# A change to a kernel

A Trainium2 kernel in Tile for eight cores. Each change is traced through the code before it is run; then its result is given, and at the end why.

## The inputs

From the reference program:

~~~python
D_MODEL = 1024
BATCH = 1
SEQ = 128
DEPTH = 2
DEC_BATCH = 1
DEC_SEQ = 128
PAST_LEN = 128
GRID_W = 64
N_EVEN = (DEPTH + 1) // 2
N_ODD = DEPTH // 2
POOL_WINDOWS = (2, 4, 8, 16)
POOL_GROUPS = 4
POOL_GROUP_DIM = D_MODEL // 8
POOL_DIM = POOL_GROUPS * POOL_GROUP_DIM
HEAD_DIM = 64
N_Q_HEADS = (D_MODEL // 2) // HEAD_DIM
N_KV_HEADS = 2
Q_PER_KV = N_Q_HEADS // N_KV_HEADS
Q_DIM = N_Q_HEADS * HEAD_DIM
KV_DIM = N_KV_HEADS * HEAD_DIM
ATTN_WINDOW = 128
ATTN_BLOCK = 128
ATTN_SCALE = HEAD_DIM ** -0.5
ROPE_BASE = 10000.0
ROPE_AXIS_DIM = HEAD_DIM // 2
IN_AB = POOL_DIM + Q_DIM + 2 * KV_DIM
MIX_AB = POOL_DIM + Q_DIM
CONV_DIM = D_MODEL
CONV_WIDTH = 31
N_GROUPS = 4
EXPERTS_PER_GROUP = 4
N_EXPERTS = N_GROUPS * EXPERTS_PER_GROUP
TOP_K_IN_GROUP = 2
EXPERT_HIDDEN = D_MODEL // 2
EPS = 1e-6
NEG_BIG = -1e30
kernel_name = "hybrid_pool_swa_conformer_hmoe_dit_step"
~~~

The reference program's inputs, by name, type and shape, before any split over the cores:

~~~text
x_prompt: bfloat16 [1, 128, 1024]
x_sample: bfloat16 [1, 128, 1024]
cache_k: bfloat16 [1, 1, 128, 2, 64]
cache_v: bfloat16 [1, 1, 128, 2, 64]
c: bfloat16 [1, 1024]
c_ctx: bfloat16 [1024]
w_ada: bfloat16 [2, 1024, 6144]
b_ada: bfloat16 [2, 6144]
norm_mix_g: bfloat16 [2, 1024]
norm_ffn_g: bfloat16 [2, 1024]
w_in_ab: bfloat16 [1, 1024, 1280]
pool_w: bfloat16 [1, 4, 128, 128]
pool_scale: bfloat16 [1, 512]
attn_sink: bfloat16 [1, 8]
w_out_ab: bfloat16 [1, 1024, 1024]
conv_w1: bfloat16 [1, 1024, 2048]
conv_b1: bfloat16 [1, 2048]
conv_dw: bfloat16 [1, 31, 1024]
conv_dw_b: bfloat16 [1, 1024]
conv_ln_g: bfloat16 [1, 1024]
conv_ln_b: bfloat16 [1, 1024]
conv_w2: bfloat16 [1, 1024, 1024]
conv_b2: bfloat16 [1, 1024]
router_grp: bfloat16 [2, 1024, 4]
router_exp: bfloat16 [2, 4, 1024, 4]
moe_w1: bfloat16 [2, 16, 1024, 512]
moe_w3: bfloat16 [2, 16, 1024, 512]
moe_w2: bfloat16 [2, 16, 512, 1024]
final_g: bfloat16 [1024]
~~~

## The kernel

This version passes the check below.

~~~python
import numpy as np
import ml_dtypes
from concourse import mybir
import concourse.bass as bass
BF = mybir.dt.bfloat16
F32 = mybir.dt.float32
I32 = mybir.dt.int32
A = mybir.AluOpType
AF = mybir.ActivationFunctionType
AX = mybir.AxisListType
ALL = ("core_a", "core_b", "hbm")
EPS = 1e-6
C = 64
def input_shard_spec():
    return {
        "c": (None, ALL),
        "c_ctx": (ALL,),
        "w_ada": (None, ALL, None),
        "cache_k": (None, None, None, "core_a", None),
        "cache_v": (None, None, None, "core_a", None),
        "pool_w": (None, ("core_a", "core_b"), None, "hbm"),
        "pool_scale": (None, ALL),
        "attn_sink": (None, ALL),
        "conv_dw": (None, None, ALL),
        "conv_dw_b": (None, ALL),
        "moe_w1": (None, ALL, None, None),
        "moe_w3": (None, ALL, None, None),
        "moe_w2": (None, ALL, None, None),
    }
def _tables():
    n = np.arange(128)
    inv = 10000.0 ** (-np.arange(0, 32, 2, dtype=np.float32) / np.float32(32))
    def tab(p):
        ang = p[:, None].astype(np.float32) * inv[None, :].astype(np.float32)
        ang = np.concatenate([ang, ang], axis=-1)
        return np.cos(ang), np.sin(ang)
    cr, sr = tab(n // 64)
    cc, sc = tab(n % 64)
    cos = np.concatenate([cr, cc], axis=-1).T
    sin = np.concatenate([sr, sc], axis=-1).T
    f = np.zeros((128, 256), np.float32)
    f[:, 0:128] = np.concatenate([cos * 0.125, cos], 0)
    f[:, 128:256] = np.concatenate([sin * 0.125, sin], 0)
    b = np.zeros((128, 512), np.float32)
    b[:, 0:128] = np.eye(128)
    b[:, 128:256] = (n[:, None] < n[None, :]) - 1000.0 * np.eye(128)
    b[:, 256:512] = np.arange(256)[None, :]
    m = np.zeros((4, 128, 128), np.float32)
    for g, w in enumerate((2, 4, 8, 16)):
        lo = w // 2
        hi = w - lo - 1
        for t in range(128):
            s, e = max(t - lo, 0), min(t + hi + 1, 128)
            m[g, s:e, t] = 1.0 / (e - s)
            m[g, t, t] -= 1.0
    return f, b.astype(ml_dtypes.bfloat16), m.astype(ml_dtypes.bfloat16)
def kernel(tc, ins, outs):
    nc = tc.nc
    E = mybir.EngineType
    pid = nc.partition_id()
    with tc.sbuf_pool(name="sb", bufs=1) as sb, tc.psum_pool(name="pp", bufs=1) as pp:
        with tc.manual_schedule(engines={E.PE, E.DVE, E.Activation, E.SP}):
            _body(tc, ins, outs, pid, sb, pp)
def _body(tc, ins, outs, pid, sb, pp):
    nc = tc.nc
    G = [list(range(8))]
    V, S, P, D = nc.vector, nc.scalar, nc.tensor, nc.sync
    tf, tb, tm = _tables()
    tabf = nc.inline_tensor(tf, name="tabf")
    tabb = nc.inline_tensor(tb, name="tabb")
    tabm = nc.inline_tensor(tm, name="tabm")
    SYNC = mybir.DependencyInfo(mybir.DependencyClass.Sync, mybir.DependencyReason.DATA)
    def p1(dt=F32, cols=512):
        return pp.tile([128, cols], dt, name="p1", tag="p1", bufs=8)
    def T(shape, dt, name, tag=None, bufs=1):
        return sb.tile(shape, dt, name=name, tag=tag or name, bufs=bufs)
    def B4(shape, name):
        return sb.tile(shape, BF, name=name, tag="b4", bufs=3)
    stream = []
    gates, held = {}, []
    def big(out, in_, lag=4, gate=None):
        i = D.dma_start(out=out, in_=in_)
        if len(stream) >= lag:
            tc.add_manual_dep(i.ins, stream[-lag].ins.name, SYNC, reason="throttle")
        if gate:
            held.append((i, gate))
        stream.append(i)
    block = {}
    def open_block(outs_, n):
        block["ctx"] = tc.collective(replica_groups=G, shared_outs=outs_, sems=n)
        block["cc"] = block["ctx"].__enter__()
        block["k"] = 0
    def close_block():
        block["ctx"].__exit__(None, None, None)
    def exchange(out, in_, pat, sizes=None, form="repeat", wait=True):
        cc = block["cc"]
        sem = cc.sems[block["k"]]
        block["k"] += 1
        inc = cc.remote_dma_broadcast_einops(out, in_, remote_sem=sem, sizes=sizes, **{form: pat})
        if not wait:
            return lambda: cc.wait_inc(sem, inc, acquire=[out])
        cc.wait_inc(sem, inc, acquire=[out])
    def RB(shape, name, tag, dt=BF):
        return sb.tile(shape, dt, name=name, tag=tag, bufs=1)
    LN_SET, SILU_SET = "natural_log_exp_and_others", "silu_and_others"
    S.preload_act_table_set("exp_and_others")
    cs_raw = T([128, 2], BF, "cs_raw")
    D.dma_start(out=cs_raw[:, 0:1], in_=ins["c_ctx"][:].unsqueeze(1))
    S.dma_start(out=cs_raw[:, 1:2], in_=ins["c"][:].rearrange("o p -> p o"))
    wada = [T([128, 6144], BF, "wada0", tag="wada")]
    xtok = B4([128, 2, 1024], "xtok")
    big(wada[0][:, 0:1024], ins["w_ada"][0, :, 0:1024], 99)
    big(wada[0][:, 1024:2048], ins["w_ada"][0, :, 1024:2048], 99)
    big(xtok[:, 0], ins["x_prompt"][0], 99)
    big(xtok[:, 1], ins["x_sample"][0], 99)
    cb = T([128, 512], BF, "cb")
    D.dma_start(out=cb[:], in_=tabb[:])
    identb, umat = cb[:, 0:128], cb[:, 128:256]
    bada = T([128, 2, 6, 8], BF, "bada")
    D.dma_start(out=bada[:, 0], in_=ins["b_ada"][0].rearrange("(c p j) -> p c j", c=6, j=8))
    gvec = T([128, 6, 8], BF, "gvec")
    D.dma_start(out=gvec[:, 0:2], in_=ins["norm_mix_g"].rearrange("l (p j) -> p l j", j=8))
    wz = T([128, 8, 320], BF, "wz", tag="wz")
    wkv = T([128, 8, 256], BF, "wkv")
    w_in = ins["w_in_ab"][0].rearrange("(p k) f -> p k f", k=8)
    ckt = T([128, 64], BF, "ckt")
    cvt = T([128, 64], BF, "cvt")
    wpool = T([128, 64], BF, "wpool")
    mg = T([128, 128], BF, "mg")
    scraw = T([128, 1], BF, "scraw")
    sinkb = T([1, 1], BF, "sinkb")
    xown = T([32, 1024], BF, "xown", tag="t2", bufs=3)
    rraw = T([128, 2, 5, 32], BF, "rraw")
    cf = T([128, 256], F32, "cf")
    cosT, sinT = cf[:, 0:128], cf[:, 128:256]
    V.memset(scraw[:], 1.0)
    big(wkv[:, 0:4], w_in[:, 0:4, 1024:1280], 99, gate="m0a")
    big(wkv[:, 4:8], w_in[:, 4:8, 1024:1280], 99)
    big(wz[:, :, 0:64], w_in[:, :, bass.ds(pid * 64 + 512, 64)], 99)
    big(wz[:, 0:4, 192:320], w_in[:, 0:4, bass.ds((pid // 2) * 128, 128)])
    big(wz[:, 4:8, 192:320], w_in[:, 4:8, bass.ds((pid // 2) * 128, 128)])
    D.dma_start(out=ckt[:], in_=ins["cache_k"][0, 0, :, 0, :])
    big(wada[0][:, 2048:3072], ins["w_ada"][0, :, 2048:3072])
    D.dma_start(out=cf[:], in_=tabf[:])
    D.dma_start(out=sinkb[:], in_=ins["attn_sink"][:])
    big(wada[0][:, 3072:4096], ins["w_ada"][0, :, 3072:4096])
    D.dma_start(out=mg[:], in_=tabm[bass.ds(pid // 2, 1), :, :].rearrange("o p f -> (o p) f"))
    big(wada[0][:, 4096:5120], ins["w_ada"][0, :, 4096:5120])
    D.dma_start(out=cvt[:], in_=ins["cache_v"][0, 0, :, 0, :])
    big(wada[0][:, 5120:6144], ins["w_ada"][0, :, 5120:6144])
    D.dma_start(out=wpool[:], in_=ins["pool_w"][0, 0])
    wo = T([128, 1024], BF, "wo")
    big(wo[0:64], ins["w_out_ab"][0, bass.ds(pid * 64, 64), :])
    D.dma_start(out=scraw[0:64, :], in_=ins["pool_scale"][0].unsqueeze(1))
    big(wo[64:128], ins["w_out_ab"][0, bass.ds(pid * 64 + 512, 64), :])
    vrow = T([50, 128], BF, "vrow")
    small = [
        lambda: D.dma_start(out=xown[0:16, :], in_=ins["x_prompt"][0, bass.ds(pid * 16, 16), :]),
        lambda: D.dma_start(out=xown[16:32, :], in_=ins["x_sample"][0, bass.ds(pid * 16, 16), :]),
        lambda: D.dma_start(out=gvec[:, 2:4], in_=ins["norm_ffn_g"].rearrange("l (p j) -> p l j", j=8)),
        lambda: D.dma_start(out=rraw[:, 0, 0], in_=ins["router_grp"][0].rearrange("(p k) e -> p (k e)", k=8)),
        lambda: D.dma_start(out=rraw[:, 0, 1:5], in_=ins["router_exp"][0].rearrange("g (p k) e -> p g (k e)", k=8)),
        lambda: D.dma_start(out=vrow[16:47, :], in_=ins["conv_dw"][0]),
        lambda: D.dma_start(out=vrow[0:8, :], in_=ins["conv_ln_g"][0].rearrange("(k p) -> k p", p=128)),
        lambda: D.dma_start(out=vrow[8:16, :], in_=ins["conv_ln_b"][0].rearrange("(k p) -> k p", p=128)),
        lambda: D.dma_start(out=vrow[47:48, :], in_=ins["conv_dw_b"][:]),
        lambda: D.dma_start(out=vrow[48:50, :], in_=ins["conv_b1"][0].rearrange("(h c) -> h c", h=2)[:, bass.ds(pid * 128, 128)]),
        lambda: D.dma_start(out=bada[:, 1], in_=ins["b_ada"][1].rearrange("(c p j) -> p c j", c=6, j=8)),
    ]
    w1t, w3t, w2t = {}, {}, {}
    def load_moe(l, gate):
        w1t[l] = T([128, 2, 8, 512], BF, f"moe_w1_{l}")
        w3t[l] = T([128, 2, 8, 512], BF, f"moe_w3_{l}")
        for e in range(2):
            for nm, t in (("moe_w1", w1t[l]), ("moe_w3", w3t[l])):
                for q in range(4):
                    big(t[:, e, 2 * q:2 * q + 2], ins[nm][l, e].rearrange("(p k) f -> p k f", k=8)[:, 2 * q:2 * q + 2],
                        gate=gate.get(e * 8 + (nm == "moe_w3") * 4 + q))
                    if small:
                        small.pop(0)()
    def load_w2(l, gate):
        w2t[l] = T([128, 2, 4, 1024], BF, f"moe_w2_{l}", tag="moe_w2")
        for q in range(4):
            for e in range(2):
                big(w2t[l][:, e, q], ins["moe_w2"][l, e].rearrange("(k p) n -> p k n", p=128)[:, q], gate=gate if q + e == 0 else None)
    load_moe(0, {7: "m0b"})
    wada.append(T([128, 6144], BF, "wada1", tag="wada"))
    def load_wada1(a, b):
        for q in range(a, b):
            big(wada[1][:, q * 1024:(q + 1) * 1024], ins["w_ada"][1, :, q * 1024:(q + 1) * 1024])
    load_wada1(0, 2)
    load_w2(0, "h2_0")
    load_wada1(2, 6)
    wc1 = T([128, 8, 2, 128], BF, "wc1", tag="wz")
    for h in range(2):
        big(wc1[:, :, h], ins["conv_w1"][0].rearrange("(p k) f -> p k f", k=8)[:, :, bass.ds(pid * 128 + 1024 * h, 128)])
    D.dma_start(out=gvec[:, 5], in_=ins["conv_b2"][0].rearrange("(p j) -> p j", j=8))
    D.dma_start(out=rraw[:, 1, 0], in_=ins["router_grp"][1].rearrange("(p k) e -> p (k e)", k=8))
    D.dma_start(out=rraw[:, 1, 1:5], in_=ins["router_exp"][1].rearrange("g (p k) e -> p g (k e)", k=8))
    wc2 = T([128, 8, 1024], BF, "wc2")
    for q in range(8):
        big(wc2[:, q], ins["conv_w2"][0, q * 128:(q + 1) * 128, :], gate="yr1" if q == 2 else None)
    D.dma_start(out=gvec[:, 4], in_=ins["final_g"][:].rearrange("(p j) -> p j", j=8))
    def warm(n):
        pw = p1()
        for _ in range(n):
            P.matmul(pw[:], lhsT=onesw[:, 0:128], rhs=onesw[:], start=True, stop=True)
    ones_mean = T([128, 128], BF, "ones_mean")
    V.memset(ones_mean[:], 1.0 / 1024)
    onesw = T([128, 512], BF, "onesw")
    V.memset(onesw[:], 1.0)
    ones_b = onesw[:, 0:128]
    warm(6)
    epst = T([128, 1], F32, "epst")
    V.memset(epst[:], EPS)
    def bc16(ap):
        return ap.rearrange("p j s -> p (j s)").unsqueeze(2).broadcast_to([128, ap.shape[1] * 2, 16])
    def v3(ap):
        return ap.rearrange("p j (s t) -> p (j s) t", s=2)
    def bcj(ap, n=8):
        return ap.unsqueeze(1).broadcast_to([128, n, 32])
    def rs_lnexp(out, in_, parts, scale=1.0):
        S.activation(out, in_, AF.Ln, bias=epst[0:parts, 0:1], scale=scale)
        S.activation(out, out, AF.Exp, scale=-0.5)
    th_c = T([128, 2], F32, "th_c")
    S.activation(th_c[:], cs_raw[:], AF.Tanh, scale=0.5)
    S.preload_act_table_set(LN_SET)
    csf = T([128, 2], F32, "csf")
    V.scalar_tensor_tensor(out=csf[:], in0=th_c[:], scalar=1.0, in1=cs_raw[:], op0=A.add, op1=A.mult)
    cs = T([128, 2], BF, "cs")
    V.tensor_scalar(out=cs[:], in0=csf[:], scalar1=0.5, scalar2=None, op0=A.mult)
    mods = T([128, 2, 6, 8, 2], F32, "mods")
    class Mod:
        def __init__(self, l, c0, c1, nm):
            self.l, self.c0, self.c1, self.nm, self.n = l, c0, c1, nm, (c1 - c0) * 16
            self.allp = RB([128, 9, self.n], nm + "_all", "mall" + nm[-1], F32)
            self.out = self.allp[:, 0:8]
        def bias(self):
            V.tensor_copy(self.allp[:, 8].rearrange("p (c s) -> p c s", s=2),
                          bada[:, self.l, self.c0:self.c1].rearrange("p c j -> p (c j)").unsqueeze(2).broadcast_to([128, self.n // 2, 2]))
        def mm(self):
            l, c0, n = self.l, self.c0, self.n
            self.pm = p1()
            wv = wada[l][:].rearrange("k (c p j) -> k c j p", c=6, j=8)
            for ci in range(c0, self.c1):
                for j in range(8):
                    i = (ci - c0) * 8 + j
                    P.matmul(self.pm[:, 2 * i:2 * i + 2], lhsT=wv[:, ci, j, :], rhs=cs[:], start=True, stop=True)
            part = T([128, n], F32, self.nm + "_part")
            gates[self.nm] = V.tensor_copy(part[:], self.pm[:, 0:n])
            exchange(self.out, part[:], "R p f -> S p R f")
        def red(self):
            V.tensor_reduce(out=mods[:, self.l, self.c0:self.c1].rearrange("p c j s -> p (c j s)"),
                            in_=self.allp[:].rearrange("p r f -> p f r"), axis=AX.X, op=A.add)
    def scale_of(l, chunk, gi, nm):
        t = T([128, 8, 2], F32, nm)
        V.scalar_tensor_tensor(out=t[:], in0=mods[:, l, chunk], scalar=1.0,
                               in1=gvec[:, gi].unsqueeze(2).broadcast_to([128, 8, 2]), op0=A.add, op1=A.mult)
        return t
    m0a, m0g, m0b = Mod(0, 0, 2, "m0a"), Mod(0, 2, 3, "m0g"), Mod(0, 3, 6, "m0b")
    yr0 = RB([128, 8, 256], "yr0", "ra")
    htok0 = RB([128, 2, 1024], "htok0", "rb")
    gat0 = RB([128, 2, 18], "gat0", "gat", F32)
    open_block([m0a.out, m0g.out, yr0[:], m0b.out, htok0[:], gat0[:]], 6)
    m0a.mm()
    m0a.bias()
    warm(5)
    ssq = T([128, 2], F32, "ssq")
    junk = B4([128, 2, 1024], "junk")
    rst0 = T([128, 2], F32, "rst0")
    xn = B4([128, 2, 1024], "xn")
    S.activation(junk[:, 0], xtok[:, 0], AF.Square, accum_out=ssq[:, 0:1])
    V.scalar_tensor_tensor(out=junk[:, 1], in0=xtok[:, 1], scalar=1.0, in1=xtok[:, 1], op0=A.mult, op1=A.mult, accum_out=ssq[:, 1:2])
    pst = []
    for s in range(2):
        rs_lnexp(rst0[:, s:s + 1], ssq[:, s:s + 1], 128, 1.0 / 1024)
        V.tensor_scalar(out=xn[:, s], in0=xtok[:, s], scalar1=rst0[:, s:s + 1], scalar2=None, op0=A.mult)
        pst.append([p1(BF, 512), p1(BF, 512)])
        xv = xn[:, s].rearrange("t (p j) -> t j p", j=8)
        for j in range(8):
            P.transpose(pst[s][j // 4][:, (j % 4) * 128:(j % 4 + 1) * 128], xv[:, j, :], identb)
    S.copy(wz[:, :, 64:192].rearrange("p k (x d) -> p k x d", x=2),
           wkv[:].rearrange("p k (x h d) -> p k x h d", x=2, h=2)[:, :, :, bass.ds(pid // 4, 1), :].rearrange("p k x o d -> p k x (o d)"))
    wrot = T([128, 8, 128], BF, "wrot", tag="t2", bufs=3)
    zv = wz[:, :, 0:128].rearrange("p k (b h d) -> p k b h d", h=2, d=16)
    rv = wrot[:].rearrange("p k (b h d) -> p k b h d", h=2, d=16)
    warm(2)
    m0a.red()
    A1 = scale_of(0, 1, 0, "A1")
    hT = B4([128, 2, 8, 128], "hT")
    psqk, psva = [p1(), None], [p1(), None]
    for s in range(2):
        for jj, j in enumerate((0, 4, 1, 5, 2, 6, 3, 7)):
            o, i = hT[:, s, j], pst[s][j // 4][:, (j % 4) * 128:(j % 4 + 1) * 128]
            if j >= 4:
                S.activation(o, i, AF.Identity, scale=A1[:, j, s:s + 1], bias=mods[:, 0, 0, j, s:s + 1])
            else:
                V.tensor_scalar(out=o, in0=i, scalar1=A1[:, j, s:s + 1], scalar2=mods[:, 0, 0, j, s:s + 1], op0=A.mult, op1=A.add)
            if s == 1 and jj == 0:
                V.tensor_scalar(out=rv[:, :, :, 0, :], in0=zv[:, :, :, 1, :], scalar1=-1.0, scalar2=None, op0=A.mult)
                V.tensor_copy(rv[:, :, :, 1, :], zv[:, :, :, 0, :])
                psqk[1], psva[1], psrot = p1(), p1(), p1()
            f, l = jj == 0, jj == 7
            P.matmul(psqk[s][:, 0:128], lhsT=wz[:, j, 0:128], rhs=o, start=f, stop=l)
            if s == 1:
                P.matmul(psrot[:, 0:128], lhsT=wrot[:, j, :], rhs=o, start=f, stop=l)
            P.matmul(psva[s][:, 0:192], lhsT=o, rhs=wz[:, j, 128:320], start=f, stop=l)
    psc = p1(BF, 1024)
    P.transpose(psc[0:64, 0:128], ckt[:], identb)
    kcT = T([64, 128], BF, "kcT")
    S.copy(kcT[:], psc[0:64, 0:128])
    ones1 = T([1, 128], F32, "ones1")
    V.memset(ones1[:], 1.0)
    sink1 = T([1, 1], F32, "sink1")
    S.copy(sink1[:], sinkb[:])
    qT = T([64, 2, 128], BF, "qT")
    kT = T([64, 2, 128], BF, "kT")
    r1 = T([128, 128], F32, "r1")
    r2 = T([128, 128], F32, "r2")
    atok = T([128, 2, 128], BF, "atok")
    vtok = T([128, 2, 64], BF, "vtok")
    S.mul(qT[:, 0], psqk[0][0:64, 0:128], 0.125)
    S.copy(kT[:, 0], psqk[0][64:128, 0:128])
    S.copy(atok[:, 0], psva[0][:, 64:192])
    S.copy(vtok[:, 0], psva[0][:, 0:64])
    V.tensor_tensor(out=r1[:], in0=psqk[1][:, 0:128], in1=cosT, op=A.mult)
    V.tensor_tensor(out=r2[:], in0=psrot[:, 0:128], in1=sinT, op=A.mult)
    V.tensor_tensor(out=qT[:, 1], in0=r1[0:64, :], in1=r2[0:64, :], op=A.add)
    V.tensor_tensor(out=kT[:, 1], in0=r1[64:128, :], in1=r2[64:128, :], op=A.add)
    pss = [p1(), p1()]
    P.matmul(pss[0][:, 128:129], lhsT=ones1[:], rhs=sink1[:], start=True, stop=True)
    P.matmul(pss[1][:, 256:257], lhsT=ones1[:], rhs=sink1[:], start=True, stop=True)
    P.matmul(pss[0][:, 0:128], lhsT=qT[:, 0], rhs=kT[:, 0], start=True, stop=True)
    P.matmul(pss[1][:, 128:256], lhsT=qT[:, 1], rhs=kcT[:], start=True, stop=True)
    P.matmul(pss[1][:, 0:128], lhsT=qT[:, 1], rhs=kT[:, 1], start=True, stop=True)
    nm = T([128, 2], F32, "nm")
    pr = T([128, 386], F32, "pr", tag="t2", bufs=3)
    den = T([128, 2], F32, "den")
    rden = T([128, 2], F32, "rden")
    prn = T([128, 384], BF, "prn")
    V.reduce_max(out=nm[:, 0:1], in_=pss[0][:, 0:129], axis=AX.X, negate=True)
    S.activation(pr[:, 0:129], pss[0][:, 0:129], AF.Exp, bias=nm[:, 0:1], accum_out=den[:, 0:1])
    V.reduce_max(out=nm[:, 1:2], in_=pss[1][:, 0:257], axis=AX.X, negate=True)
    S.activation(pr[:, 129:386], pss[1][:, 0:257], AF.Exp, bias=nm[:, 1:2], accum_out=den[:, 1:2])
    S.copy(atok[:, 1], psva[1][:, 64:192])
    S.copy(vtok[:, 1], psva[1][:, 0:64])
    m0g.mm()
    m0g.bias()
    V.reciprocal(rden[:, 0:1], den[:, 0:1])
    V.tensor_scalar(out=prn[:, 0:128], in0=pr[:, 0:128], scalar1=rden[:, 0:1], scalar2=None, op0=A.mult)
    V.reciprocal(rden[:, 1:2], den[:, 1:2])
    V.tensor_scalar(out=prn[:, 128:384], in0=pr[:, 129:385], scalar1=rden[:, 1:2], scalar2=None, op0=A.mult)
    psp = p1()
    poolT = T([128, 256], BF, "poolT")
    pspt = [p1(BF, 1024), p1(BF, 1024)]
    pT = T([128, 384], BF, "pT")
    psy = [p1(), p1()]
    P.matmul(psp[:, 0:128], lhsT=atok[:, 0, :], rhs=mg[:], start=True, stop=True)
    P.matmul(psp[:, 128:256], lhsT=atok[:, 1, :], rhs=mg[:], start=True, stop=True)
    P.transpose(pspt[0][:, 0:128], prn[:, 0:128], identb)
    S.copy(pT[:, 0:128], pspt[0][:, 0:128])
    S.copy(poolT[:], psp[:, 0:256])
    P.transpose(pspt[1][:, 0:128], prn[:, 128:256], identb)
    P.transpose(pspt[1][:, 128:256], prn[:, 256:384], identb)
    V.tensor_copy(pT[:, 128:384], pspt[1][:, 0:256])
    P.matmul(psy[0][64:128, 0:128], lhsT=vtok[:, 0, :], rhs=pT[:, 0:128], start=True, stop=True)
    P.matmul(psy[0][0:64, 0:128], lhsT=wpool[:], rhs=poolT[:, 0:128], start=True, stop=True)
    P.matmul(psy[1][0:64, 0:128], lhsT=wpool[:], rhs=poolT[:, 128:256], start=True, stop=True)
    P.matmul(psy[1][64:128, 0:128], lhsT=vtok[:, 1, :], rhs=pT[:, 128:256], start=True, stop=False)
    P.matmul(psy[1][64:128, 0:128], lhsT=cvt[:], rhs=pT[:, 256:384], start=False, stop=True)
    scol = T([128, 1], F32, "scol")
    V.tensor_copy(scol[:], scraw[:])
    ysrc = T([128, 8, 32], BF, "ysrc")
    V.tensor_scalar(out=ysrc[:, :, 0:16], in0=psy[0][:, 0:128].rearrange("p (r t) -> p r t", t=16), scalar1=scol[:, 0:1], scalar2=None, op0=A.mult)
    S.mul(ysrc[:, :, 16:32], psy[1][:, 0:128].rearrange("p (r t) -> p r t", t=16), scol[:, 0:1])
    def exchange_sum(yr, ysb):
        exchange(yr[:], ysb[:].rearrange("p r j t -> p r (j t)"), "R p S f -> S p R f", form="rearrange")
    def psum_sum(yr):
        ps = p1()
        for r in range(8):
            P.matmul(ps[:, 0:256], lhsT=identb, rhs=yr[:, r, :], start=(r == 0), stop=(r == 7))
        return ps[:, 0:256].rearrange("p (j t) -> p j t", j=8)
    def combine(ysb, lhs, rhs):
        for q in range(4):
            for h in range(2):
                ps = p1()
                for j in range(2):
                    P.matmul(ps[:, j * 128:(j + 1) * 128], lhsT=lhs(q * 2 + j), rhs=rhs(q, h), start=True, stop=True)
                src = ps[:, 0:256].rearrange("p (j r t) -> p j r t", j=2, r=4)
                dst = ysb[:, 4 * h:4 * h + 4, q * 2:q * 2 + 2, :].rearrange("p r j t -> p j r t")
                i = (V.tensor_copy if h == 0 else S.copy)(dst, src)
        return i
    ysb0 = B4([128, 8, 8, 32], "ysb0")
    wov = wo[:].rearrange("p (n j) -> p j n", j=8)
    combine(ysb0, lambda j: wov[:, j, :], lambda q, h: ysrc[:, 4 * h:4 * h + 4, :].rearrange("p r t -> p (r t)"))
    exchange_sum(yr0, ysb0)
    m0g.red()
    m0b.mm()
    m0b.bias()
    psx = p1(BF, 1024)
    xov = xown[:].rearrange("t (p j) -> t j p", j=8)
    for j in range(8):
        P.transpose(psx[:, j * 32:(j + 1) * 32], xov[:, j, :], identb[0:32, 0:32])
    x0 = T([128, 8, 32], F32, "x0", tag="xres", bufs=3)
    S.copy(x0[:].rearrange("p j t -> p (j t)"), psx[:, 0:256])
    pskv = p1()
    for j in range(8):
        P.matmul(pskv[:, 0:256], lhsT=hT[:, 0, j], rhs=wkv[:, j, :], start=(j == 0), stop=(j == 7))
    kvo = T([128, 256], BF, "kvo")
    S.copy(kvo[:], pskv[:, 0:256])
    S.dma_start(out=outs[2][0, 0].rearrange("n h d -> n (h d)"), in_=kvo[:, 0:128])
    S.dma_start(out=outs[3][0, 0].rearrange("n h d -> n (h d)"), in_=kvo[:, 128:256])
    wrf = T([128, 2, 8, 20], F32, "wrf")
    def router_w(l):
        V.tensor_copy(wrf[:, l, :, 0:4], rraw[:, l, 0].rearrange("p (k e) -> p k e", k=8))
        V.tensor_copy(wrf[:, l, :, 4:20].rearrange("p k (g e) -> p g k e", g=4), rraw[:, l, 1:5].rearrange("p g (k e) -> p g k e", k=8))
    cB, AmL, bbL = {}, {}, {}
    def router_bias(l):
        AmL[l] = scale_of(l, 4, 2 + l, f"Am{l}")
        bbL[l] = T([128, 8, 32], F32, "bb")
        V.tensor_copy(v3(bbL[l][:]), bc16(mods[:, l, 3]))
    def router_bias_mm(l):
        pb = p1()
        for j in range(8):
            P.matmul(pb[0:32, 0:20], lhsT=bbL[l][:, j, :], rhs=wrf[:, l, j, :], start=(j == 0), stop=(j == 7))
        cB[l] = T([32, 20], F32, f"cB{l}")
        V.tensor_copy(cB[l][:], pb[0:32, 0:20])
    router_w(0)
    sum4 = T([128, 32], BF, "sum4")
    sum4f = T([128, 32], F32, "sum4f")
    V.tensor_reduce(out=sum4f[:], in_=identb.rearrange("p (g t) -> p t g", g=4), axis=AX.X, op=A.add)
    V.tensor_copy(sum4[:], sum4f[:])
    iotam = T([128, 256], F32, "iotam", tag="cf")
    V.tensor_scalar(out=iotam[:], in0=cb[:, 256:512], scalar1=-1000.0, scalar2=None, op0=A.add)
    def residual(x, ps, gate, nm):
        t = T([128, 8, 32], F32, nm + "_t", tag="res_t")
        y = T([128, 8, 32], F32, nm, tag="xres", bufs=3)
        V.tensor_tensor(out=v3(t[:]), in0=v3(ps), in1=bc16(gate), op=A.mult)
        V.tensor_tensor(out=y[:], in0=t[:], in1=x, op=A.add)
        return y
    def square(x):
        sq = T([128, 8, 32], BF, "sq", tag="sq")
        S.activation(sq[:], x, AF.Square)
        return sq
    def rstd_bc(sq):
        ps = p1()
        for j in range(8):
            P.matmul(ps[:, 0:32], lhsT=ones_mean[:], rhs=sq[:, j, :], start=(j == 0), stop=(j == 7))
        return ps[:, 0:32]
    def rstd_tok(sq):
        ps = p1()
        for j in range(8):
            P.matmul(ps[0:32, 0:1], lhsT=sq[:, j, :], rhs=ones_mean[:, 0:1], start=(j == 0), stop=(j == 7))
        return ps[0:32, 0:1]
    m0b.red()
    router_bias(0)
    warm(2)
    x1 = residual(x0[:], psum_sum(yr0), mods[:, 0, 2], "x1")
    def moe(l, x, xname, htok, gat, fill_ag, next_block, fill_disp, fill_e0, fill_a0, fill_e1, fill_ex):
        n_ = "f"
        Bm = mods[:, l, 3]
        sq = square(x[:])
        xa = T([128, 8, 32], F32, n_ + "xa", tag="tmp1k", bufs=3)
        V.tensor_tensor(out=v3(xa[:]), in0=v3(x[:]), in1=bc16(AmL[l][:]), op=A.mult)
        pv, pb = rstd_tok(sq), rstd_bc(sq)
        pr_ = p1()
        for j in range(8):
            P.matmul(pr_[0:32, 0:20], lhsT=xa[:, j, :], rhs=wrf[:, l, j, :], start=(j == 0), stop=(j == 7))
        router_bias_mm(l)
        rt = T([32, 1], F32, n_ + "rt")
        rb = T([128, 32], F32, n_ + "rb")
        S.activation(rt[:], pv, AF.Ln, bias=epst[0:32, 0:1])
        S.activation(rb[:], pb, AF.Ln, bias=epst[:, 0:1])
        S.activation(rt[:], rt[:], AF.Exp, scale=-0.5)
        S.activation(rb[:], rb[:], AF.Exp, scale=-0.5)
        h = T([128, 8, 32], BF, n_ + "h", tag="hh")
        hx = T([128, 8, 32], F32, n_ + "hx", tag="tmp1k", bufs=3)
        pt = [p1(BF, 512), p1(BF, 512)]
        def hpart(q, step):
            sl = slice(4 * q, 4 * q + 4)
            if step == 0:
                V.tensor_tensor(out=hx[:, sl], in0=xa[:, sl], in1=bcj(rb[:], 4), op=A.mult)
            else:
                V.tensor_tensor(out=v3(h[:, sl]), in0=v3(hx[:, sl]), in1=bc16(Bm[:, sl]), op=A.add)
                for j in range(4 * q, 4 * q + 4):
                    P.transpose(pt[q][0:32, (j - 4 * q) * 128:(j - 4 * q + 1) * 128], h[:, j, :], identb)
        lg = T([32, 20], F32, n_ + "lg")
        V.scalar_tensor_tensor(out=lg[:], in0=pr_[0:32, 0:20], scalar=rt[:, 0:1], in1=cB[l][:], op0=A.mult, op1=A.add)
        hpart(0, 0)
        gm = T([32, 2], F32, n_ + "gm")
        V.reduce_max(out=gm[:, 0:1], in_=lg[:, 0:4], axis=AX.X)
        V.reduce_max(out=gm[:, 1:2], in_=lg[:, 0:4], axis=AX.X, negate=True)
        hpart(0, 1)
        pay = T([32, 18], F32, n_ + "pay")
        ge = T([32, 4], F32, n_ + "ge")
        S.activation(ge[:], lg[:, 0:4], AF.Exp, bias=gm[:, 1:2], accum_out=pay[:, 17:18])
        pen = T([32, 4], F32, n_ + "pen")
        V.tensor_scalar(out=pen[:], in0=lg[:, 0:4], scalar1=gm[:, 0:1], scalar2=1.0, op0=A.is_equal, op1=A.subtract)
        hpart(1, 0)
        em = T([32, 16], F32, n_ + "em")
        V.scalar_tensor_tensor(out=em[:].rearrange("p (g e) -> p g e", g=4), in0=pen[:].unsqueeze(2).broadcast_to([32, 4, 4]), scalar=1e30,
                               in1=lg[:, 4:20].rearrange("p (g e) -> p g e", g=4), op0=A.mult, op1=A.add)
        hpart(1, 1)
        nv = T([32, 1], F32, n_ + "nv")
        V.reduce_max(out=nv[:], in_=em[:], axis=AX.X, negate=True)
        t8 = T([32, 8], F32, n_ + "t8")
        V.max(out=t8[:], in_=em[:])
        ee = T([32, 16], F32, n_ + "ee")
        S.activation(ee[:], em[:], AF.Exp, bias=nv[:, 0:1])
        hsrc = T([32, 1024], BF, n_ + "hsrc", tag="t2", bufs=3)
        S.copy(hsrc[:, 0:512], pt[0][0:32, :])
        V.scalar_tensor_tensor(out=pay[:, 0:16], in0=em[:], scalar=t8[:, 1:2], in1=ee[:], op0=A.is_ge, op1=A.mult, accum_out=pay[:, 16:17])
        gates[f"h2_{l}"] = V.tensor_copy(hsrc[:, 512:1024], pt[1][0:32, :])
        S.preload_act_table_set(SILU_SET)
        pat = "R (s t) f -> S (R t) s f"
        exchange(gat[:], pay[:], pat, sizes=dict(s=2, t=16))
        exchange(htok[:], hsrc[:], pat, sizes=dict(s=2, t=16))
        yr = next_block()
        fill_ag()
        mk = T([128, 2, 2], BF, n_ + "mk")
        V.tensor_scalar(out=mk[:], in0=gat[:, :, bass.ds(pid * 2, 2)], scalar1=0.0, scalar2=None, op0=A.is_gt)
        psn = p1()
        P.matmul(psn[:, 0:2], lhsT=umat, rhs=mk[:, 0], start=True, stop=True)
        P.matmul(psn[:, 2:4], lhsT=umat, rhs=mk[:, 1], start=True, stop=False)
        P.matmul(psn[:, 2:4], lhsT=ones_b, rhs=mk[:, 0], start=False, stop=True)
        P.matmul(psn[:, 4:6], lhsT=ones_b, rhs=mk[:, 0], start=True, stop=False)
        P.matmul(psn[:, 4:6], lhsT=ones_b, rhs=mk[:, 1], start=False, stop=True)
        pos = T([128, 6], F32, n_ + "pos")
        V.tensor_copy(pos[:], psn[:, 0:6])
        sel0 = T([128, 4, C], BF, n_ + "sel")
        V.tensor_tensor(out=sel0[:], in0=iotam[:, 0:C].unsqueeze(1).broadcast_to([128, 4, C]),
                        in1=pos[:, 0:4].unsqueeze(2).broadcast_to([128, 4, C]), op=A.is_equal)
        g2 = T([128, 2, 2], F32, n_ + "g2")
        gd = T([128, 2], F32, n_ + "gd")
        V.tensor_tensor(out=gd[:], in0=gat[:, :, 16], in1=gat[:, :, 17], op=A.mult)
        V.reciprocal(gd[:], gd[:])
        V.tensor_tensor(out=g2[:], in0=gat[:, :, bass.ds(pid * 2, 2)], in1=gd[:].unsqueeze(2).broadcast_to([128, 2, 2]), op=A.mult)
        ysb = B4([128, 8, 8, 32], "ysb")
        ph = [p1() for _ in range(4)]
        hs = T([128, 8, 2 * C], BF, n_ + "hs", tag="t2", bufs=3)
        sv = sel0[:].rearrange("p (s e) c -> p s (e c)", s=2)
        for q in range(4):
            for j in range(2):
                jj = 2 * q + j
                for s in range(2):
                    P.matmul(ph[q][:, j * 128:(j + 1) * 128], lhsT=htok[:, s, jj * 128:(jj + 1) * 128], rhs=sv[:, s], start=(s == 0), stop=(s == 1))
            (V.tensor_copy if q % 2 == 0 else S.copy)(hs[:, 2 * q:2 * q + 2].rearrange("p j c -> p (j c)"), ph[q][:, 0:256])
        fill_disp()
        ov = T([1, 4], F32, n_ + "ov")
        unit_t = T([1, 16], I32, n_ + "unit")
        V.tensor_scalar(out=unit_t[:, 13:15], in0=pos[0:1, 4:6], scalar1=float(C), scalar2=None, op0=A.is_gt)
        V.tensor_scalar(out=ov[:, 0:2], in0=pos[0:1, 4:6], scalar1=2.0 * C, scalar2=None, op0=A.is_gt)
        V.scalar_tensor_tensor(out=ov[:, 2:4], in0=pos[0:1, 4:6], scalar=3.0 * C, in1=ov[:, 0:2], op0=A.is_gt, op1=A.add)
        ue = T([1, 6], F32, n_ + "ue")
        uo = T([1, 6], F32, n_ + "uo")
        V.tensor_scalar(out=ue[:], in0=cb[0:1, 256:262], scalar1=ov[:, 2:3], scalar2=None, op0=A.is_ge)
        V.tensor_copy(unit_t[:, 0:6], ue[:])
        V.tensor_scalar(out=uo[:], in0=ue[:], scalar1=ov[:, 2:3], scalar2=-2.0, op0=A.mult, op1=A.add)
        V.tensor_tensor(out=uo[:], in0=cb[0:1, 256:262], in1=uo[:], op=A.subtract)
        V.tensor_scalar(out=unit_t[:, 6:12], in0=uo[:], scalar1=float(C), scalar2=None, op0=A.mult)
        V.tensor_tensor(out=unit_t[:, 12:13], in0=ov[:, 2:3], in1=ov[:, 3:4], op=A.add)
        om = T([1, 1], F32, n_ + "om")
        V.reduce_max(out=om[:], in_=pos[0:1, 4:6], axis=AX.X)
        V.tensor_scalar(out=unit_t[:, 15:16], in0=om[:], scalar1=float(C), scalar2=None, op0=A.is_gt)
        selg0 = T([128, 4, C], BF, n_ + "selg")
        V.tensor_tensor(out=selg0[:], in0=sel0[:], in1=g2[:].rearrange("p s e -> p (s e)").unsqueeze(2).broadcast_to([128, 4, C]), op=A.mult)
        aT = T([128, 2, 4, C], BF, n_ + "aT")
        phg, phu = [p1(), p1()], [p1(), p1()]
        for e in range(2):
            for ps, w in ((phg[e], w1t), (phu[e], w3t)):
                for ft in range(4):
                    for j in range(8):
                        P.matmul(ps[:, ft * C:(ft + 1) * C], lhsT=w[l][:, e, j, ft * 128:(ft + 1) * 128], rhs=hs[:, j, e * C:(e + 1) * C], start=(j == 0), stop=(j == 7))
            u = T([128, 4 * C], F32, n_ + "u", bufs=2)
            if e == 0:
                fill_a0()
                anyov = nc.values_load(unit_t[0:1, 15:16], min_val=0, max_val=1)
            S.activation(u[:], phg[e][:, 0:4 * C], AF.Silu)
            (fill_e0, fill_e1)[e]()
            V.tensor_tensor(out=aT[:, e].rearrange("p f c -> p (f c)"), in0=u[:], in1=phu[e][:, 0:4 * C], op=A.mult)
            if e == 0:
                pst_ = p1(BF, 1024)
                gv = selg0[:].rearrange("p (s e) c -> p s (e c)", s=2)
                for s in range(2):
                    P.transpose(pst_[:, s * 128:(s + 1) * 128], gv[:, s], identb)
                sgT = T([128, 8, 2, 16], BF, n_ + "sgT")
                S.copy(sgT[:].rearrange("p r s t -> p s r t"), pst_[:, 0:256].rearrange("p (s r t) -> p s r t", s=2, r=8))
        py = [p1() for _ in range(4)]
        yo = T([128, 1024], BF, n_ + "yo", tag="t2", bufs=3)
        w2v = w2t[l][:].rearrange("p e f (n j) -> p e f j n", j=8)
        for h_ in range(4):
            for ft in range(4):
                for e in range(2):
                    P.matmul(py[h_][e * C:(e + 1) * C, 0:256], lhsT=aT[:, e, ft, :], rhs=w2v[:, e, ft, 2 * h_:2 * h_ + 2, :], start=(ft == 0), stop=(ft == 3))
            (S.copy if h_ % 2 == 0 else V.tensor_copy)(yo[:, h_ * 256:(h_ + 1) * 256], py[h_][:, 0:256])
        def tok(t, h):
            return t[:, 4 * h:4 * h + 4].rearrange("p r s t -> p (r s t)")
        gates[f"yr{l + 1}"] = combine(ysb, lambda j: yo[:, j * 128:(j + 1) * 128], lambda q, h: tok(sgT, h))
        def flex(e, iv=None):
            if iv is None:
                es = slice(e, e + 1)
                io = iotam[:, C:2 * C]
                hi = C
            else:
                EN = mybir.EngineType
                es = bass.ds(nc.values_load(unit_t[0:1, bass.ds(iv, 1)], engines=[EN.PE, EN.DVE], min_val=0, max_val=1), 1)
                io = iotam[:, bass.ds(nc.values_load(unit_t[0:1, bass.ds(iv + 6, 1)], engines=[EN.DVE], min_val=C, max_val=3 * C), C)]
                hi = 0
            sel = T([128, 2, C], BF, n_ + "sel", tag=n_ + "sel")
            V.tensor_tensor(out=sel[:], in0=io.unsqueeze(1).broadcast_to([128, 2, C]),
                            in1=pos[:, 0:4].rearrange("p (s e) -> p s e", s=2)[:, :, es].broadcast_to([128, 2, C]), op=A.is_equal)
            phf = [p1(), p1()]
            hsf = T([128, 8, C], BF, n_ + "hsf", tag="t2", bufs=3)
            for q in range(2):
                for j in range(4 * q, 4 * q + 4):
                    for s in range(2):
                        P.matmul(phf[q][:, (j - 4 * q) * C:(j - 4 * q + 1) * C], lhsT=htok[:, s, j * 128:(j + 1) * 128], rhs=sel[:, s], start=(s == 0), stop=(s == 1))
                (V.tensor_copy if q == 0 else S.copy)(hsf[:, 4 * q:4 * q + 4].rearrange("p j c -> p (j c)"), phf[q][:, 0:4 * C])
            selg = T([128, 2, 2, C], BF, n_ + "selg", tag=n_ + "selg")
            for dup in range(2):
                V.tensor_tensor(out=selg[:, :, dup], in0=sel[:], in1=g2[:, :, es].broadcast_to([128, 2, C]), op=A.mult)
            pg, pu = p1(), p1()
            for j in range(8):
                P.matmul(pg[0:C, :], lhsT=hsf[:, j], rhs=w1t[l][:, es, j, :].rearrange("p o c -> p (o c)"), start=(j == 0), stop=(j == 7))
                P.matmul(pu[hi:hi + C, :], lhsT=hsf[:, j], rhs=w3t[l][:, es, j, :].rearrange("p o c -> p (o c)"), start=(j == 0), stop=(j == 7))
            pq = p1(BF, 1024)
            for s in range(2):
                P.transpose(pq[:, s * 128:(s + 1) * 128], selg[:, s].rearrange("p d c -> p (d c)"), identb)
            pc = {}
            for q in range(2):
                for h in range(2):
                    pc[q, h] = p1()
                    P.matmul(pc[q, h][:], lhsT=identb, rhs=ysb[:, 4 * h:4 * h + 4, 4 * q:4 * q + 4, :].rearrange("p r j t -> p j r t"), start=True, stop=False)
            sgf = T([128, 8, 2, 16], BF, n_ + "sgf")
            u = T([128, 8 * C], F32, n_ + "uf", tag="t2", bufs=3)
            at = T([C, 8 * C], BF, n_ + "at")
            for z in range(2):
                zs = slice(z * 4 * C, (z + 1) * 4 * C)
                S.activation(u[hi:hi + C, zs], pg[0:C, zs], AF.Silu)
                V.tensor_tensor(out=at[:, zs], in0=u[hi:hi + C, zs], in1=pu[hi:hi + C, zs], op=A.mult)
            S.copy(sgf[:].rearrange("p r s t -> p s r t"), pq[:, 0:256].rearrange("p (s r t) -> p s r t", s=2, r=8))
            pa = pq
            for ft in range(4):
                P.transpose(pa[:, 256 + ft * C:256 + (ft + 1) * C], at[:, ft * 128:(ft + 1) * 128], identb[0:C, 0:C])
            af = T([128, 4, C], BF, n_ + "af")
            V.tensor_copy(af[:].rearrange("p f c -> p (f c)"), pa[:, 256:256 + 4 * C])
            pyf = [pg, pu]
            yof = T([128, 1024], BF, n_ + "yof", tag="t2", bufs=3)
            for ft in range(4):
                for h_ in range(2):
                    wv = w2v[:, es, ft, 4 * h_:4 * h_ + 4, :].rearrange("p o j n -> p (o j) n")
                    P.matmul(pyf[h_][h_ * hi:h_ * hi + C, :], lhsT=af[:, ft, :], rhs=wv, start=(ft == 0), stop=(ft == 3))
            for h_ in range(2):
                r = slice(h_ * hi, h_ * hi + C)
                (S.copy if h_ == 0 else V.tensor_copy)(yof[r, h_ * 512:(h_ + 1) * 512], pyf[h_][r])
            for q in range(2):
                r = slice(q * hi, q * hi + C)
                for h in range(2):
                    for j in range(4):
                        jj = 4 * q + j
                        P.matmul(pc[q, h][:, j * 128:(j + 1) * 128], lhsT=yof[r, jj * 128:(jj + 1) * 128], rhs=tok(sgf[r], h), start=False, stop=(j == 3))
                    dst = ysb[:, 4 * h:4 * h + 4, q * 4:q * 4 + 4, :].rearrange("p r j t -> p j r t")
                    (V.tensor_copy if h == 0 else S.copy)(dst, pc[q, h][:].rearrange("p (j r t) -> p j r t", j=4, r=4))
        with tc.If(anyov > 0):
            for e in range(2):
                with tc.If(nc.values_load(unit_t[0:1, 13 + e:14 + e], min_val=0, max_val=1) > 0):
                    flex(e)
            nun = nc.values_load(unit_t[0:1, 12:13], min_val=0, max_val=4)
            with tc.If(nun > 0):
                with tc.For_i(0, nun, 1) as iv:
                    flex(None, iv)
        S.preload_act_table_set(LN_SET)
        exchange_sum(yr, ysb)
        fill_ex()
        return residual(x[:], psum_sum(yr), mods[:, l, 5], xname)
    diag = T([128, 31, 128], BF, "diag")
    upad = T([128, 2, 160], BF, "upad")
    vc = T([128, 50], F32, "vc")
    lng, lnb, dw, dwb, b1u = vc[:, 0:8], vc[:, 8:16], vc[:, 16:47], vc[:, 47:48], vc[:, 48:49]
    b1g = T([128, 1], F32, "b1g")
    dwh = T([128, 31], F32, "dwh")
    def conv_prep():
        router_w(1)
        psv = p1(BF, 1024)
        P.transpose(psv[:, 0:50], vrow[:], identb[0:50, 0:50])
        V.tensor_copy(vc[:], psv[:, 0:50])
        V.tensor_scalar(out=b1g[:], in0=vc[:, 49:50], scalar1=0.5, scalar2=None, op0=A.mult)
        V.tensor_scalar(out=dwh[:], in0=dw, scalar1=0.5, scalar2=None, op0=A.mult)
        V.memset(upad[:], 0.0)
    def mkdiag(a, b, act=False):
        for k in range(a, b):
            if act:
                S.mul(diag[:, k], identb, dwh[:, k:k + 1])
                continue
            V.tensor_scalar(out=diag[:, k], in0=identb, scalar1=dw[:, k:k + 1], scalar2=0.5, op0=A.mult, op1=A.mult)
    gb = T([128, 8, 2], F32, "gb")
    A3h = []
    def l1_mods():
        m1[0].mm()
        m1[0].bias()
        warm(4)
    def l1_prep():
        m1[0].red()
        A3h.append(scale_of(1, 1, 1, "A3"))
    def nop():
        pass
    def block2():
        close_block()
        m1.extend([Mod(1, 0, 2, "m1a"), Mod(1, 2, 6, "m1b")])
        ex.extend([RB([128, 8, 256], "yr1", "rc"), RB([128, 8, 256], "hall", "rd"), T([128, 8, 32], BF, "ua")])
        open_block([m1[0].out, ex[0][:], ex[1][:], m1[1].out, ex[2][:]], 5)
        return ex[0]
    m1, ex = [], []
    x2 = moe(0, x1, "x2", htok0, gat0, l1_mods, block2, conv_prep, lambda: mkdiag(0, 11), lambda: mkdiag(11, 17, True), lambda: (l1_prep(), mkdiag(17, 22)), nop)
    sq = square(x2[:])
    xa = T([128, 8, 32], F32, "cxa", tag="tmp1k", bufs=3)
    V.tensor_tensor(out=v3(xa[:]), in0=v3(x2[:]), in1=bc16(A3h[0][:]), op=A.mult)
    rb = T([128, 32], F32, "crb")
    rs_lnexp(rb[:], rstd_bc(sq), 128)
    S.preload_act_table_set(SILU_SET)
    h3 = T([128, 8, 32], BF, "h3", tag="hh")
    V.tensor_tensor(out=xa[:], in0=xa[:], in1=bcj(rb[:]), op=A.mult)
    gates["h3"] = V.tensor_tensor(out=v3(h3[:]), in0=v3(xa[:]), in1=bc16(mods[:, 1, 0]), op=A.add)
    load_moe(1, {0: "h3", 9: "usrc"})
    load_w2(1, None)
    m1b, hall, ua = m1[1], ex[1], ex[2]
    exchange(hall[:], h3[:].rearrange("p j t -> p (j t)"), "R p f -> S p R f")
    m1b.mm()
    m1b.bias()
    warm(3)
    mkdiag(22, 31)
    hv = hall[:].rearrange("p r (j t) -> p r j t", j=8)
    psu, psg = p1(), p1()
    for j in range(8):
        P.matmul(psg[:, 0:256], lhsT=wc1[:, j, 1, :], rhs=hv[:, :, j, :], start=(j == 0), stop=(j == 7))
    for j in range(8):
        P.matmul(psu[:, 0:256], lhsT=wc1[:, j, 0, :], rhs=hv[:, :, j, :], start=(j == 0), stop=(j == 7))
    thg = T([128, 256], F32, "thg", tag="tmp1k", bufs=3)
    S.activation(thg[:], psg[:, 0:256], AF.Tanh, scale=0.5, bias=b1g[:, 0:1])
    S.preload_act_table_set(LN_SET)
    V.tensor_scalar(out=thg[:], in0=thg[:], scalar1=1.0, scalar2=None, op0=A.add)
    for s in range(2):
        i1 = thg[:].rearrange("p (r s t) -> p s r t", r=8, s=2)[:, s]
        i0 = psu[:, 0:256].rearrange("p (r s t) -> p s r t", r=8, s=2)[:, s]
        V.scalar_tensor_tensor(out=upad[:, s, 15:143].rearrange("p (r t) -> p r t", r=8), in0=i0, scalar=b1u, in1=i1, op0=A.add, op1=A.mult)
    psd = p1()
    for k in range(31):
        P.matmul(psd[:, 0:256], lhsT=diag[:, k], rhs=upad[:, :, k:k + 128], start=(k == 0), stop=(k == 30))
    usrc = T([128, 8, 32], BF, "usrc")
    for s in range(2):
        o = usrc[:, :, s * 16:(s + 1) * 16]
        i = psd[:, s * 128:(s + 1) * 128].rearrange("p (r t) -> p r t", t=16)
        if s == 0:
            gates["usrc"] = V.tensor_scalar(out=o, in0=i, scalar1=dwb, scalar2=None, op0=A.add)
        else:
            S.activation(o, i, AF.Identity, bias=dwb)
    exchange(ua[:], usrc[:], "R p S f -> S p R f", form="rearrange")
    close_block()
    htok1 = RB([128, 2, 1024], "htok1", "ra")
    gat1 = RB([128, 2, 18], "gat1", "gat", F32)
    yr2 = RB([128, 8, 256], "yr2", "rb")
    fall = RB([128, 2, 1024], "fall", "rc")
    open_block([htok1[:], gat1[:], yr2[:], fall[:]], 5)
    m1b.red()
    router_bias(1)
    V.tensor_tensor(out=gb[:], in0=mods[:, 1, 2], in1=gvec[:, 5].unsqueeze(2).broadcast_to([128, 8, 2]), op=A.mult)
    x2b = T([128, 8, 32], F32, "x2b", tag="xres", bufs=3)
    V.tensor_tensor(out=v3(x2b[:]), in0=v3(x2[:]), in1=bc16(gb[:]), op=A.add)
    psm = p1()
    for r in range(8):
        P.matmul(psm[:, 0:32], lhsT=ones_mean[:], rhs=ua[:, r, :], start=(r == 0), stop=(r == 7))
    d = T([128, 8, 32], F32, "d", tag="tmp1k", bufs=3)
    V.tensor_tensor(out=d[:], in0=ua[:], in1=bcj(psm[:, 0:32]), op=A.subtract)
    sq = square(d[:])
    V.tensor_tensor(out=d[:], in0=d[:], in1=lng.unsqueeze(2).broadcast_to([128, 8, 32]), op=A.mult)
    rl = T([128, 32], F32, "rl")
    rs_lnexp(rl[:], rstd_bc(sq), 128)
    S.preload_act_table_set(SILU_SET)
    vs = T([128, 8, 32], BF, "vs")
    for q in range(2):
        sl = slice(4 * q, 4 * q + 4)
        V.tensor_tensor(out=d[:, sl], in0=d[:, sl], in1=bcj(rl[:], 4), op=A.mult)
        V.tensor_tensor(out=d[:, sl], in0=d[:, sl], in1=lnb[:, sl].unsqueeze(2).broadcast_to([128, 4, 32]), op=A.add)
        S.activation(vs[:, sl], d[:, sl], AF.Silu)
    S.preload_act_table_set(LN_SET)
    pw4 = [p1(), p1()]
    w4 = T([128, 1024], BF, "w4", tag="t2", bufs=3)
    wcv = wc2[:].rearrange("p r (n j) -> p r j n", j=8)
    for h in range(2):
        for a in range(2):
            for g in range(4):
                P.matmul(pw4[h][32 * g:32 * g + 32, :], lhsT=vs[:, g + 4 * a, :], rhs=wcv[:, g + 4 * a, 4 * h:4 * h + 4, :], start=(a == 0), stop=(a == 1), tile_position=(0, 32 * g))
        (V.tensor_copy if h == 0 else S.copy)(w4[:, h * 512:(h + 1) * 512], pw4[h][:])
    psw = p1()
    for j in range(8):
        P.matmul(psw[:, j * 32:(j + 1) * 32], lhsT=w4[:, j * 128:(j + 1) * 128], rhs=sum4[:], start=True, stop=True)
    x3 = residual(x2b[:], psw[:, 0:256].rearrange("p (j t) -> p j t", j=8), mods[:, 1, 2], "x3")
    x4 = moe(1, x3, "x4", htok1, gat1, lambda: warm(7), lambda: yr2, nop, nop, nop, nop, nop)
    sq = square(x4[:])
    yf = T([128, 8, 32], BF, "yf", tag="tmp1k", bufs=3)
    V.tensor_tensor(out=yf[:], in0=x4[:], in1=gvec[:, 4].unsqueeze(2).broadcast_to([128, 8, 32]), op=A.mult)
    pv = rstd_tok(sq)
    pf = [p1(BF, 512), p1(BF, 512)]
    for j in range(8):
        P.transpose(pf[j // 4][0:32, (j % 4) * 128:(j % 4 + 1) * 128], yf[:, j, :], identb)
    rf = T([32, 1], F32, "rf")
    rs_lnexp(rf[:], pv, 32)
    fsrc = T([32, 128, 8], BF, "fsrc", tag="t2", bufs=3)
    for a in range(2):
        for h in range(2):
            q = h if a == 0 else 1 - h
            o = fsrc[:, 64 * h:64 * h + 64, 4 * q:4 * q + 4].rearrange("t p j -> t j p")
            i = pf[q][0:32, :].rearrange("t (j p) -> t j p", j=4)[:, :, 64 * h:64 * h + 64]
            if h == 0:
                V.tensor_scalar(out=o, in0=i, scalar1=rf[:, 0:1], scalar2=None, op0=A.mult)
            else:
                S.mul(o, i, rf[:, 0:1])
    fw = [exchange(fall[:, a], fsrc[16 * a:16 * a + 16].rearrange("t p j -> t (p j)"), "R t f -> S (R t) f", wait=False) for a in range(2)]
    fw[0]()
    nc.sync.dma_start(out=outs[0][0], in_=fall[:, 0])
    fw[1]()
    nc.scalar.dma_start(out=outs[1][0], in_=fall[:, 1])
    close_block()
    for i, g in held:
        tc.add_manual_dep(i.ins, gates[g].ins.name, SYNC, reason="hold")
~~~

## The check

Each version is built for the chip and then run in the instruction-level simulator with its race detector on. The run must end, and the outputs must be finite and agree with the reference within bounds. A version can fail by a data race, a semaphore race, a deadlock, NaN or inf, wrong values, a read of memory that it has not written, or a refusal by the build. The simulator fills memory that was never written with NaN and refuses most reads of bytes that still belong to an earlier tile. Tile gives a tile its slot at its first write; tiles of one tag take their slots in the order in which the code first writes them, while other ready work may be reordered; a deadlock over slots is found when the kernel is built.

## Change 1, to the kernel above

~~~diff
--- before.py
+++ after.py
@@ -166,6 +166,9 @@
         lambda: D.dma_start(out=vrow[47:48, :], in_=ins["conv_dw_b"][:]),
         lambda: D.dma_start(out=vrow[48:50, :], in_=ins["conv_b1"][0].rearrange("(h c) -> h c", h=2)[:, bass.ds(pid * 128, 128)]),
         lambda: D.dma_start(out=bada[:, 1], in_=ins["b_ada"][1].rearrange("(c p j) -> p c j", c=6, j=8)),
+        lambda: D.dma_start(out=gvec[:, 5], in_=ins["conv_b2"][0].rearrange("(p j) -> p j", j=8)),
+        lambda: D.dma_start(out=rraw[:, 1, 0], in_=ins["router_grp"][1].rearrange("(p k) e -> p (k e)", k=8)),
+        lambda: D.dma_start(out=rraw[:, 1, 1:5], in_=ins["router_exp"][1].rearrange("g (p k) e -> p g (k e)", k=8)),
     ]
     w1t, w3t, w2t = {}, {}, {}
     def load_moe(l, gate):
@@ -178,25 +181,23 @@
                         gate=gate.get(e * 8 + (nm == "moe_w3") * 4 + q))
                     if small:
                         small.pop(0)()
+                    if l == 0 and (e, nm, q) == (1, "moe_w1", 3):
+                        load_wada1(0, 2)
     def load_w2(l, gate):
         w2t[l] = T([128, 2, 4, 1024], BF, f"moe_w2_{l}", tag="moe_w2")
         for q in range(4):
             for e in range(2):
                 big(w2t[l][:, e, q], ins["moe_w2"][l, e].rearrange("(k p) n -> p k n", p=128)[:, q], gate=gate if q + e == 0 else None)
-    load_moe(0, {7: "m0b"})
-    wada.append(T([128, 6144], BF, "wada1", tag="wada"))
     def load_wada1(a, b):
         for q in range(a, b):
             big(wada[1][:, q * 1024:(q + 1) * 1024], ins["w_ada"][1, :, q * 1024:(q + 1) * 1024])
-    load_wada1(0, 2)
+    wada.append(T([128, 6144], BF, "wada1", tag="wada"))
+    load_moe(0, {7: "m0b"})
     load_w2(0, "h2_0")
     load_wada1(2, 6)
     wc1 = T([128, 8, 2, 128], BF, "wc1", tag="wz")
     for h in range(2):
         big(wc1[:, :, h], ins["conv_w1"][0].rearrange("(p k) f -> p k f", k=8)[:, :, bass.ds(pid * 128 + 1024 * h, 128)])
-    D.dma_start(out=gvec[:, 5], in_=ins["conv_b2"][0].rearrange("(p j) -> p j", j=8))
-    D.dma_start(out=rraw[:, 1, 0], in_=ins["router_grp"][1].rearrange("(p k) e -> p (k e)", k=8))
-    D.dma_start(out=rraw[:, 1, 1:5], in_=ins["router_exp"][1].rearrange("g (p k) e -> p g (k e)", k=8))
     wc2 = T([128, 8, 1024], BF, "wc2")
     for q in range(8):
         big(wc2[:, q], ins["conv_w2"][0, q * 128:(q + 1) * 128, :], gate="yr1" if q == 2 else None)
@@ -680,7 +681,6 @@
     b1g = T([128, 1], F32, "b1g")
     dwh = T([128, 31], F32, "dwh")
     def conv_prep():
-        router_w(1)
         psv = p1(BF, 1024)
         P.transpose(psv[:, 0:50], vrow[:], identb[0:50, 0:50])
         V.tensor_copy(vc[:], psv[:, 0:50])
~~~

### Trace

1. The diff by hunk.
 - `small` gains three DMAs, into `gvec[:, 5]`, `rraw[:, 1, 0]` and `rraw[:, 1, 1:5]`.
 - `load_moe` gains a call of `load_wada1(0, 2)` when `l == 0` and `(e, nm, q) == (1, "moe_w1", 3)`; it touches tag `wada` and the `stream` list.
 - `load_wada1` and the `wada.append` move above `load_moe(0, ...)`.
 - The three old DMAs after `wc1` go.
 - `conv_prep` loses `router_w(1)`, which touched `wrf` and `rraw`.

2. Are all entries of `small` issued? The list held 11 and now holds 14. `load_moe(0)` makes 2 x 2 x 4 = 16 `big` calls, each followed by one pop. Trip 0 pops `xown[0:16]`; trip 10 pops `bada[:, 1]`; trips 11, 12 and 13 pop the three new ones; trips 14 and 15 find the list empty. All 14 go out, and their destinations and shapes match the removed lines. `gvec[:, 5]` is read in `gb`, long afterwards, through a tracked tile. This closes.

3. Does the moved `load_wada1` have its names? `wada.append(...)` and the `def` both stand before `load_moe(0, ...)`, so `wada[1]` exists at trip 11 (e=1, w1, q=3, index 8+3). For `load_moe(1, ...)` the condition on `l` is false, so it is not loaded twice. Columns 0:2048 come here and 2048:6144 from `load_wada1(2, 6)`: all 6 pieces are written.

4. Can the earlier place block SP for ever? Tag `wada` has one slot, so the first write of `wada1` needs the last reader of `wada[0]`, which is `m0b.mm()`. On SP it sits after index 11. Index 7 (e=0, w3, q=3) already carries gate `"m0b"`, the `tensor_copy` of the part that `m0b.mm` computes. SP therefore passes index 7 only once those matmuls have finished, and the slot is free by index 11. What `m0b.mm` needs (`wada[0]`, `cs`) is loaded before index 7, and attention's inputs, `wo` and `scraw` also come earlier in the SP order. `xown` pops at indices 0 and 1, `rraw[:, 0]` at 3 and 4. No cycle.

5. Does the throttle make a backward edge? `big` takes `stream[-4]`, always an earlier DMA on the same list. At index 11's `load_wada1` the fourth last is trip 8, then trip 9; the first w3 load of expert 1 looks back at trip 10. All edges point to earlier work. The gates keyed 7, `"h2_0"` and `"yr1"` stay on the same `big` calls. This closes too.

6. Who writes `wrf[:, 1]` now? `wrf = T([128, 2, 8, 20], F32, "wrf")` has both layers. Its only writer is `router_w(l)`: two `V.tensor_copy` into `wrf[:, l, :, 0:4]` and `wrf[:, l, :, 4:20]`. The calls in the code were `router_w(0)` before `sum4` and `router_w(1)` in `conv_prep`. The second is removed and no hunk adds another. `rraw[:, 1]` still arrives by DMA but nothing reads it.

7. Who reads `wrf[:, 1]`? `moe(1, x3, ...)` issues `P.matmul(pr_[0:32, 0:20], lhsT=xa[:, j, :], rhs=wrf[:, l, j, :], ...)` for j = 0..7, with l = 1. `router_bias_mm(1)` reads the same columns for `pb`. Per partition the layer-1 half is 8 x 20 x 4 = 640 bytes, from byte 640 to 1280 of the tile; layer 0's copies end at 640. The tag `wrf` is its own, with one buffer and one tile, so no earlier tile of that tag left finite data there.

8. Could a branch skip the read? The matmuls are in straight-line code of `moe`, outside `tc.If`. The read happens on every schedule and core. Unwritten bytes hold the NaN fill, so `pr_`, `cB[1]` and then `lg`, `em` and `pay` would be NaN: the routing of layer 1 has no defined value.

9. What else did `conv_prep` carry? The `psv` transpose, `vc`, `b1g`, `dwh` and the memset of `upad` remain; `router_w` made no PSUM tile, so the `p1` order is unchanged.

10. Forecast: the load reordering holds. The fault is certain on every schedule: layer 1's router matmuls read the half of `wrf` that nothing writes any more. The unwritten read comes first; NaN in the logits is only its consequence.

Verdict before the run: it reads memory that it has not written, or goes out of bounds (chance of passing: 2 in 100).

### Result

The version read memory that it had not written, or went out of bounds.

~~~text
concourse.bass_interp.WorkerFailure: Worker process crashed during simulation: 1 (exit code 1), 2 (exit code 1), 3 (exit code 1), 4 (exit code 1), 5 (exit code 1), 6 (exit code 1), 7 (exit code 1), 8 (exit code 1)
Worker 1 raised RuntimeError: Attempt to read data for sbuf tensor wrf_553 (id: 75) accessed memory that's uninitialized
(The other workers' errors are in this exception's `raised`, and on stderr.)
~~~

## Trying a fix

Steps 6 and 7 found it: the message's `wrf_553` is the tile `wrf`, whose layer-1 half lost its only writer with the removed `router_w(1)`. The repair restores that call in `conv_prep`, its former DVE position, which precedes every layer-1 reader.

~~~diff
--- before.py
+++ after.py
@@ -682,4 +682,5 @@
     dwh = T([128, 31], F32, "dwh")
     def conv_prep():
+        router_w(1)
         psv = p1(BF, 1024)
         P.transpose(psv[:, 0:50], vrow[:], identb[0:50, 0:50])
~~~

`conv_prep` runs in layer 0's `moe`, so both copies fill `wrf[:, 1]` before `moe(1, ...)` reads it. Their source `rraw[:, 1]` is now loaded at pops 12 and 13, ahead of the `"h2_0"` gate, and adds no cycle. No tile or PSUM slot is added. The remaining risk is a fault in the moved `wada1` loads that the stopped run hid; step 4's order of SP behind `"m0b"` makes that unlikely. Chance of passing: 93 in 100.

The patched version passed the check.

The run confirms that restoring `router_w(1)` removes the unwritten read and that the moved loads hold with it; the patched version was not run on a chip. The patch cures the fault. It gives up one part of the change, the call's removal from `conv_prep`. A place right after `router_w(0)` would also write the slice before its readers, by the code; no run tried it, and none tested a moved load alone.

## Why change 1 failed

Each slice that is read must be covered by some write: a write to `wrf[:, 0]` alone leaves `wrf[:, 1]` unwritten, and loading `rraw[:, 1]` earlier does not fill it. Before the change the call in `conv_prep`, during layer 0's `moe`, supplied that write.

A chip would be harmed too. By the code, layer 1's router weights would be whatever bytes SBUF held there, and so would the routing; not run.

The trace in hindsight. The forecast was right, by the true cause. Steps 6 to 8 decided it and hold: sole writer removed, reader unconditional.

The crash came in simulation, so the build accepted the moved `wada1` load and found no slot deadlock, as step 4 held. The patched version keeps that order and ran to the end, which also agrees with steps 2, 3 and 5 in the simulator. The trace named no second fault, and the run showed none.

To carry over. When a change takes a helper's call out of one place while moving the loads that feed it, search for the call that replaces it: each slice that a later layer reads needs a remaining writer, even if the tile's other slice is written.
